# A change to a kernel

A Trainium2 kernel in Tile. Each change is traced through the code before it is run; then its result is given, and at the end why.

## The inputs

From the reference program:

~~~python
D_MODEL = 1024
BATCH = 1
SEQ = 512
DEPTH = 1
GRID_W = 64
CTX_LEN = 256
N_ADA = 6
HG_HEADS = 8
HG_DK = 128
HG_DV = 128
HG_CHUNK = 64
CONV_CH = 1024
CONV_K = 31
ATT_HEADS = 8
ATT_KV_HEADS = 4
ATT_GROUP = ATT_HEADS // ATT_KV_HEADS
HEAD_DIM = 128
ROPE_THETA = 10000.0
Q_BLOCK = 128
PEER_HEADS = 8
PEER_NKEYS = 128
PEER_EXPERTS = PEER_NKEYS * PEER_NKEYS
PEER_DQ = 256
PEER_TOPK = 16
PEER_BLOCK = 128
N_BRANCH = 3
EPS = 1e-6
ALPHA = (2 * DEPTH) ** 0.25
BETA = (8 * DEPTH) ** -0.25
IN_SPLITS = (
    ('hg_q', HG_HEADS * HG_DK),
    ('hg_f_fwd', HG_HEADS * HG_DK),
    ('hg_f_bwd', HG_HEADS * HG_DK),
    ('hg_i', HG_HEADS * HG_DV),
    ('hg_g', HG_HEADS * HG_DV),
    ('conv_glu', 2 * CONV_CH),
    ('att_q', ATT_HEADS * HEAD_DIM),
    ('att_k', ATT_KV_HEADS * HEAD_DIM),
    ('att_v', ATT_KV_HEADS * HEAD_DIM),
    ('merge_gate', N_BRANCH * D_MODEL),
)
IN_WIDTH = sum(w for _, w in IN_SPLITS)
_first_inputs = setup_inputs
~~~

The reference program's inputs, by name, type and shape:

~~~text
x: float32 [1, 512, 1024]
c: float32 [1, 1024]
ctx: float32 [1, 256, 1024]
c_ctx: float32 [1024]
w_ada: float32 [1, 1024, 6144]
b_ada: float32 [1, 6144]
w_in: float32 [1, 1024, 12288]
hg_lb_logits: float32 [1, 2, 1024]
hg_norm_g: float32 [1, 128]
w_hg_o: float32 [1, 1024, 1024]
conv_dw: float32 [1, 31, 1024]
conv_b: float32 [1, 1024]
conv_ln_g: float32 [1, 1024]
conv_ln_b: float32 [1, 1024]
w_conv_o: float32 [1, 1024, 1024]
att_qn_g: float32 [1, 128]
att_kn_g: float32 [1, 128]
w_att_o: float32 [1, 1024, 1024]
w_out: float32 [1, 1024, 1024]
ln1_g: float32 [1, 1024]
ln1_b: float32 [1, 1024]
peer_wq: float32 [1, 1024, 2048]
peer_k1: float32 [1, 128, 128]
peer_k2: float32 [1, 128, 128]
peer_u: float32 [1, 16384, 1024]
peer_v: float32 [1, 16384, 1024]
ln2_g: float32 [1, 1024]
ln2_b: float32 [1, 1024]
~~~

## The kernel

This version passes the check below. Parts that the changes do not touch are left out, as marked.

~~~python
from contextlib import ExitStack
import numpy as np
import concourse.bass as bass
import concourse.tile as tile
from concourse import mybir
from concourse.masks import make_identity
F32 = mybir.dt.float32
F32R = mybir.dt.float32r
I32 = mybir.dt.int32
U32 = mybir.dt.uint32
U8 = mybir.dt.uint8
BF16 = mybir.dt.bfloat16
F16 = mybir.dt.float16
GS = 2.0 ** 15
AF = mybir.ActivationFunctionType
ALU = mybir.AluOpType
AX = mybir.AxisListType
PSUM = bass.MemoryType.PSUM
T, TC, D, KT = 512, 256, 1024, 8
NB, NBC = T // 128, TC // 128
H = 8
NCAND = 50
TOPK = 16
EPS = 1e-6
ALPHA = 2 ** 0.25
TINY = float(np.finfo(np.float32).tiny)
LEVELS = (1, 2, 4, 8, 16, 32, 64)
Z_Q, Z_FF, Z_FB, Z_I, Z_G, Z_CA, Z_CG, Z_AQ, Z_AK, Z_AV, Z_MG = 0, 8, 16, 24, 32, 40, 48, 56, 64, 68, 72
# ... lines 29 to 31 left out
    def cols(w, n):
        w = w.reshape(KT, 128, w.shape[-1] // n, n)
        return np.ascontiguousarray(w.transpose(2, 1, 0, 3))
    def part(v):
        return np.ascontiguousarray(v.reshape(-1, 128).T)
# ... lines 37 to 78 left out
def body(tc, I, O):
    nc = tc.nc
    V, A, P, G = nc.vector, nc.scalar, nc.tensor, nc.gpsimd
    def dbg(name, src):
        if name in O:
            nc.sync.dma_start(O[name], src)
    def ap3(t, off, *dims):
        a = t[:]
        return bass.AP(tensor=a.tensor, offset=a.offset + off, ap=[list(a.ap[0])] + [list(d) for d in dims])
    def rowbc(src, n):
        return bass.AP(tensor=src.tensor, offset=src.offset, ap=[[0, 128], [1, n]])
    es = ExitStack()
    const = es.enter_context(tc.tile_pool(name="const", bufs=1))
    wes = ExitStack()
    wp = es.enter_context(tc.tile_pool(name="w", bufs=8))
    pms_ = ExitStack()
    pmm = pms_.enter_context(tc.tile_pool(name="pmm", bufs=3, space=PSUM))
    ident = const.tile([128, 128], F32, name="ident")
    make_identity(nc, ident)
    ones = const.tile([128, 1], F32, name="ones")
    V.memset(ones, 1.0)
    mhalf = const.tile([128, 8], F32, name="mhalf")
    V.memset(mhalf, -0.5)
    def wload(src, subs=(V, V), raw=None):
        raw = wp.tile([128, KT, 128], F32, name="wraw", bufs=3) if raw is None else raw
        nc.sync.dma_start(raw, src)
        his, los = [], []
        for i in range(2):
            r = raw[:, 4 * i:4 * i + 4, :]
            hi = wp.tile([128, 4, 128], F32R, name="whi")
            A.activation(hi, r, AF.Copy)
            lo = wp.tile([128, 4, 128], F32R, name="wlo")
            subs[i].tensor_sub(lo, r, hi.bitcast(F32))
            his.append(hi)
            los.append(lo)
        return his, los
    def split(hi, lo, src):
        A.activation(hi, src, AF.Copy)
        V.tensor_sub(lo, src, hi.bitcast(F32))
    def mm3(out, l, r, first, last):
        (lh, ll), (rh, rl) = l, r
        P.matmul(out, ll, rh, start=first, stop=False)
        P.matmul(out, lh, rl, start=False, stop=False)
        P.matmul(out, lh, rh, start=False, stop=last)
    def projT(out, w, x):
        for k in range(KT):
            mm3(out, [a[k // 4][:, k % 4, :] for a in w], [a[:, k, :] for a in x], k == 0, k == KT - 1)
    def pspow(out, ps, mul, tmp):
        V.tensor_scalar(tmp, ps, mul, EPS, op0=ALU.mult, op1=ALU.add)
        G.tensor_tensor(out, tmp, mhalf[:, :tmp.shape[-1]], op=ALU.pow)
    mod = const.tile([128, 48, 2], F32, name="mod")
    silc = const.tile([128, KT, 2], F32, name="silc")
    bada = const.tile([128, 48], F32, name="bada")
    cc = const.tile([128, KT, 2], F32, name="cc")
    nc.scalar.dma_start(cc, I['cc'])
    nc.scalar.dma_start(bada, I['b_ada'])
    A.activation(silc, cc, AF.Sigmoid)
    V.tensor_mul(silc, silc, cc)
    silp = const.tile([128, KT, 4], F32R, name="silp")
    V.tensor_copy(silp[:, :, 0:2], silc)
    V.tensor_sub(silp[:, :, 2:4], silc, silp[:, :, 0:2].bitcast(F32))
    comb = const.tile([128, 2], F32, name="comb")
    V.tensor_add(comb[:4, :], ident[:4, 0:2], ident[:4, 2:4])
    def ada_src(t, q_):
        return I['w_ada'][t, :, q_ * 2:q_ * 2 + 2, :].rearrange("p k (a e) -> p (k a) e", e=128)
    def ada(t, pool, row, rbufs, weights):
        ps = pmm.tile([128, 512], F32, name="mm")
        for q_ in range(4):
            his, los = weights(q_)
            for i in range(2):
                k = q_ * 2 + i
                hi, lo = [x[i].rearrange("p k e -> p (k e)") for x in (his, los)]
                P.matmul(ps[:4, :], silp[:, k, :], hi, start=k == 0, stop=False)
                P.matmul(ps[:2, :], silp[:, k, 0:2], lo, start=False, stop=k == KT - 1)
            if q_ < 3:
                yield
        row = pool.tile([128, 512], F32, name=row, bufs=rbufs)
        V.tensor_copy(row[:4, :], ps[:4, :])
        yield
        pt = pmm.tile([128, 4, 2], F32, name="mm")
        for i in range(4):
            P.matmul(pt[:, i, :], row[:4, i * 128:(i + 1) * 128], comb[:4, :], start=True, stop=True)
        V.tensor_tensor(mod[:, 4 * t:4 * t + 4, :], pt, bada[:, 4 * t:4 * t + 4, None].to_broadcast([128, 4, 2]), op=ALU.add)
        yield
    es1 = ExitStack()
    es2 = ExitStack()
    xp = es2.enter_context(tc.tile_pool(name="xp", bufs=1))
    xhl = [xp.tile([128, KT, T], F32R, name=n) for n in ("xh", "xl")]
    cxs = ExitStack()
    cx = cxs.enter_context(tc.tile_pool(name="cx", bufs=1))
    chl = [cx.tile([128, KT, TC], F32R, name=n) for n in ("ch", "cl")]
    css = ExitStack()
    cst = css.enter_context(tc.tile_pool(name="cst", bufs=1))
    masks = cst.tile([128, 7, 128], U8, name="masks")
    hgn = cst.tile([128, 1], F32, name="hgn")
    nc.scalar.dma_start(hgn, I['hg_g'])
    dw = cst.tile([128, KT, 31], F32, name="dw")
    nc.scalar.dma_start(dw, I['dw'])
    chan = {}
    for n in ('cb', 'clg', 'clb'):
        chan[n] = cst.tile([128, KT], F32, name=n)
        nc.scalar.dma_start(chan[n], I[n])
    hcs = ExitStack()
    hc = hcs.enter_context(tc.tile_pool(name="hc", bufs=1))
    og = hc.tile([128, H, T], F32, name="og")
    u = hc.tile([128, KT, T], F32, name="u")
    hs = ExitStack()
    hp = hs.enter_context(tc.tile_pool(name="hp", bufs=2))
    psc = hs.enter_context(tc.tile_pool(name="psc", bufs=2, space=PSUM))
    pms = hs.enter_context(tc.tile_pool(name="pms", bufs=3, space=PSUM))
    for half in range(2):
        ks = range(4 * half, 4 * half + 4)
        for t in (half, 2 + half):
            for _ in ada(t, hp, "sg", 2, lambda q_: wload(ada_src(t, q_), (V, V), hp.tile([128, KT, 128], F32, name=("F", "KS", "QP")[q_ % 3]))):
                pass
        V.tensor_scalar(mod[:, 8 + ks[0]:12 + ks[0], :], mod[:, 8 + ks[0]:12 + ks[0], :], 1.0, None, op0=ALU.add)
        for src, hl, j, n in (('xT', xhl, 0, T), ('cT', chl, 1, TC)):
            for k in ks:
                raw = hp.tile([128, T], F32, name="sg")
                nc.scalar.dma_start(raw[:, :n], I[src][:, k, :])
                xm = hp.tile([128, T], F32, name="KM")
                V.tensor_scalar(xm[:, :n], raw[:, :n], mod[:, 8 + k, j:j + 1], mod[:, k, j:j + 1], op0=ALU.mult, op1=ALU.add)
                split(hl[0][:, k, :], hl[1][:, k, :], xm[:, :n])
    mf = hp.tile([128, 7, 128], F32, name="F")
    nc.scalar.dma_start(mf, I['masks'])
    V.tensor_copy(masks, mf)
    lbl = cst.tile([128, 2, H], F32, name="lbl")
    nc.scalar.dma_start(lbl, I['lbl'])
    lbe = cst.tile([128, 2, H], F32, name="lbe")
    V.tensor_sub(lbe, lbl, lbl)
    A.activation(lbe, lbe, AF.Exp)
    lbp = cst.tile([128, 2, H], F32, name="lbp")
    V.reciprocal(lbp, lbe)
    V.tensor_mul(lbp, lbp, lbe)
    lb = cst.tile([128, 2, H], F32, name="lb")
    V.tensor_sub(lb, lbp, lbp)
    omlb = cst.tile([128, 2, H], F32, name="omlb")
    V.tensor_scalar(omlb, lb, -1.0, 1.0, op0=ALU.mult, op1=ALU.add)
    def gates(ps, h, d, f, k, n):
        s = hp.tile([128, T], F32, name="sg")
        A.activation(s[:, :n], ps, AF.Sigmoid)
        V.tensor_scalar(f, s[:, :n], omlb[:, d, h:h + 1], lb[:, d, h:h + 1], op0=ALU.mult, op1=ALU.add)
        V.tensor_scalar(f, f, TINY, None, op0=ALU.max)
        s = hp.tile([128, T], F32, name="sg")
        A.activation(s[:, :n], ps, AF.Sigmoid, scale=-1.0)
        V.tensor_scalar(k, s[:, :n], omlb[:, d, h:h + 1], None, op0=ALU.mult)
    def head(h, Vx, Vc):
        wq, wf, wb, wg = [wload(I['w_in'][z + h]) for z in (Z_Q, Z_FF, Z_FB, Z_G)]
        F = hp.tile([128, 2, T], F32, name="F")
        KS = hp.tile([128, 2, T], F32, name="KS")
        QP = hp.tile([128, 2, T], F32, name="QP")
        KT_ = hp.tile([128, 6, 128], F32, name="KTt")
        S = hp.tile([128, 2, NB, 128], F32, name="S")
        for d, w in ((0, wf), (1, wb)):
            ps = pmm.tile([128, T], F32, name="mm")
            projT(ps[:, :TC], w, chl)
            fc = hp.tile([128, TC], F32, name="fc")
            kc = hp.tile([128, TC], F32, name="kc")
            gates(ps[:, :TC], h, d, fc, kc, TC)
            sc = hp.tile([128, TC + 1], F32, name="scan")
            if d == 0:
                V.memset(sc[:, TC:TC + 1], 1.0)
                V.tensor_tensor_scan(ap3(sc, TC - 1, [-1, TC]), ap3(fc, TC - 1, [-1, TC]), ap3(fc, TC - 1, [-1, TC]),
                                     initial=1.0, op0=ALU.mult, op1=ALU.bypass)
                V.tensor_mul(kc, kc, sc[:, 1:])
            else:
                V.memset(sc[:, 0:1], 1.0)
                V.tensor_tensor_scan(sc[:, 1:], fc, fc, initial=1.0, op0=ALU.mult, op1=ALU.bypass)
                V.tensor_mul(kc, kc, sc[:, :TC])
            pt = pms.tile([128, NBC, 128], F32, name="ms")
            for b in range(NBC):
                P.transpose(pt[:, b, :], kc[:, b * 128:(b + 1) * 128], ident)
            kt = hp.tile([128, NBC, 128], F32, name="kct")
            A.activation(kt, pt, AF.Copy)
            ps = pms.tile([128, 128], F32, name="ms")
            for b in range(NBC):
                P.matmul(ps, kt[:, b, :], Vc[:, b, :], start=b == 0, stop=b == NBC - 1)
            V.tensor_copy(S[:, d, 0 if d == 0 else NB - 1, :], ps)
        for d, w in ((0, wf), (1, wb)):
            ps = pmm.tile([128, T], F32, name="mm")
            projT(ps, w, xhl)
            gates(ps, h, d, F[:, d, :], KS[:, d, :], T)
        ps = pmm.tile([128, T], F32, name="mm")
        projT(ps, wq, xhl)
        s = hp.tile([128, T], F32, name="sg")
        A.activation(s, ps, AF.Sigmoid)
        q = hp.tile([128, T], F32, name="q", bufs=1)
        V.tensor_mul(q, ps, s)
        for d in range(2):
            V.tensor_mul(QP[:, d, :], q, F[:, d, :])
        scT = hp.tile([128, NB, 128], F32, name="scT")
        KM = hp.tile([128, T], F32, name="KM")
        V.tensor_add(KM, KS[:, 0, :], KS[:, 1, :])
        ps = psc.tile([128, NB, 128], F32, name="sc")
# ... lines 273 to 276 left out
        for li, w_ in enumerate(LEVELS):
            n = T // w_
            KM = hp.tile([128, T], F32, name="KM")
            km4 = KM[:].rearrange("p (b x i) -> p b x i", x=2, i=w_)
            A.activation(km4, ap3(KS, 0, [2 * w_, n // 2], [T + w_, 2], [1, w_]), AF.Copy)
            ps = psc.tile([128, NB, 128], F32, name="sc")
# ... lines 283 to 290 left out
            nt = hp.tile([128, 2, n // 2], F32, name=f"tot{w_}", bufs=1)
            V.tensor_tensor(nt, ap3(tot, 0, [n, 2], [2, n // 2]), ap3(tot, 1, [n, 2], [2, n // 2]), op=ALU.mult)
            tot = nt
        for d in range(2):
            pt = pms.tile([128, 3, 128], F32, name="ms")
# ... lines 296 to 299 left out
        for d in range(2):
            for j in range(3):
                b = j if d == 0 else 3 - j
                nb = b + 1 if d == 0 else b - 1
                ps = pms.tile([128, 128], F32, name="ms")
                P.matmul(ps, KT_[:, 3 * d + b - d, :], Vx[:, b, :], start=True, stop=True)
                V.scalar_tensor_tensor(S[:, d, nb, :], S[:, d, b, :], tot[:, d, b:b + 1], ps, op0=ALU.mult, op1=ALU.add)
        oT = pms.tile([128, NB, 128], F32, name="ms")
# ... lines 308 to 312 left out
    def head_out(h, oT, wg):
        sq = hp.tile([128, T], F32, name="sg")
        A.activation(sq, oT, AF.Square)
        st = pms.tile([128, NB], F32, name="ms")
        for b in range(NB):
            P.matmul(st[:, b:b + 1], sq[:, b * 128:(b + 1) * 128], ones, start=True, stop=True)
        t1 = hp.tile([128, NB], F32, name="st1")
        rs = hp.tile([128, NB], F32, name="st2")
        pspow(rs, st, 1.0 / 128, t1)
        ps = pmm.tile([128, T], F32, name="mm")
        projT(ps, wg, xhl)
        s = hp.tile([128, T], F32, name="sg")
        A.activation(s, ps, AF.Sigmoid)
        V.scalar_tensor_tensor(s, ps, hgn, s, op0=ALU.mult, op1=ALU.mult)
        V.tensor_mul(s, oT, s)
        bc = pms.tile([128, NB, 128], F32, name="ms")
# ... lines 329 to 331 left out
    def conv(j):
        wg, wa = [wload(I['w_in'][z + j]) for z in (Z_CG, Z_CA)]
        ps = pmm.tile([128, T], F32, name="mm")
        projT(ps, wg, xhl)
        s = hp.tile([128, T], F32, name="sg")
        A.activation(s, ps, AF.Sigmoid)
        up = hp.tile([128, T + 30], F32, name="up")
        V.memset(up[:, :15], 0.0)
        V.memset(up[:, T + 15:], 0.0)
        ps = pmm.tile([128, T], F32, name="mm")
        projT(ps, wa, xhl)
        V.tensor_mul(up[:, 15:15 + T], ps, s)
        acc = u[:, j, :]
# ... lines 345 to 347 left out
    for h in range(H):
        w = wload(I['w_in'][Z_I + h])
        Vt = []
        for x, n in ((xhl, NB), (chl, NBC)):
            ps = pmm.tile([128, T], F32, name="mm")
            projT(ps[:, :n * 128], w, x)
            iT = hp.tile([128, T], F32, name="sg")
            A.activation(iT[:, :n * 128], ps[:, :n * 128], AF.Copy)
            pt = pms.tile([128, n, 128], F32, name="ms")
            for b in range(n):
                P.transpose(pt[:, b, :], iT[:, b * 128:(b + 1) * 128], ident)
            v = hp.tile([128, n, 128], F32, name=f"V{n}")
            A.activation(v, pt, AF.Copy)
            Vt.append(v)
        st = head(h, *Vt)
        conv(h)
        head_out(h, *st)
    hs.close()
    dbg('og', og)
    dbg('u', u)
    mx = ExitStack()
    mixp = mx.enter_context(tc.tile_pool(name="mixp", bufs=1, side="right"))
    mix = mixp.tile([128, KT, T], F32, name="mix")
    def merge(i, ohl, wname, pool, tmp="ms"):
        for j in range(KT):
            w = wload(I['w_in'][Z_MG + 8 * i + j])
            ps = pmm.tile([128, T], F32, name="mm")
            projT(ps, w, xhl)
            s = pool.tile([128, T], F32, name=tmp, bufs=2)
            A.activation(s, ps, AF.Sigmoid)
            w = wload(I[wname][j])
            ps = pmm.tile([128, T], F32, name="mm")
            projT(ps, w, ohl)
            if i == 0:
                V.tensor_mul(mix[:, j, :], ps, s)
            else:
                V.tensor_mul(s, ps, s)
                G.tensor_add(mix[:, j, :], mix[:, j, :], s)
    ms = ExitStack()
    mp = ms.enter_context(tc.tile_pool(name="mp", bufs=1))
    pst = ms.enter_context(tc.tile_pool(name="pst", bufs=2, space=PSUM))
    ohl = [mp.tile([128, KT, T], F32R, name=n) for n in ("ohi", "olo")]
    for j in range(KT):
        split(ohl[0][:, j, :], ohl[1][:, j, :], og[:, j, :])
    merge(0, ohl, 'w_hg_o', mp)
    def chan_mean(src, scale):
        st = pst.tile([128, NB], F32, name="st")
        for b in range(NB):
            for j in range(KT):
                P.matmul(st[:, b:b + 1], src[:, j, b * 128:(b + 1) * 128], ones, start=j == 0, stop=j == KT - 1)
        return st
    def bcast(cols):
        bc = pst.tile([128, NB, 128], F32, name="bc")
        for b in range(NB):
            P.matmul(bc[:, b, :], cols[:, b:b + 1].to_broadcast([128, 128]), ident, start=True, stop=True)
        return bc
    st = chan_mean(u, None)
    mu = mp.tile([128, NB], F32, name="mu")
    V.tensor_scalar(mu, st, 1.0 / D, None, op0=ALU.mult)
    bc = bcast(mu)
    sq = mp.tile([128, KT, T], F32, name="sq")
# ... lines 409 to 412 left out
    t1 = mp.tile([128, NB], F32, name="lt")
    rs = mp.tile([128, NB], F32, name="lrs")
    pspow(rs, st, 1.0 / D, t1)
    bc = bcast(rs)
    ohl = [mp.tile([128, KT, T], F32R, name=n) for n in ("ohi", "olo")]
    for j in range(KT):
# ... lines 419 to 421 left out
        s = mp.tile([128, T], F32, name="ms", bufs=2)
        A.activation(s, uj, AF.Sigmoid)
        V.tensor_mul(uj, uj, s)
        split(ohl[0][:, j, :], ohl[1][:, j, :], uj)
    merge(1, ohl, 'w_conv_o', mp)
    ms.close()
    hcs.close()
    css.close()
    pms_.close()
    oats = ExitStack()
    oat = oats.enter_context(tc.tile_pool(name="oat", bufs=1)).tile([128, H, T], F32, name="oat")
    ats = ExitStack()
    pmm = ats.enter_context(tc.tile_pool(name="pmm", bufs=2, space=PSUM))
    ap_ = ats.enter_context(tc.tile_pool(name="ap", bufs=2))
    pss = ats.enter_context(tc.tile_pool(name="pss", bufs=2, space=PSUM))
    ppt = ats.enter_context(tc.tile_pool(name="ppt", bufs=2, space=PSUM))
    cosT = ap_.tile([128, T], F32, name="cosT", bufs=1)
    sinT = ap_.tile([128, T], F32, name="sinT", bufs=1)
    swap = ap_.tile([128, 128], F32, name="swap", bufs=1)
    qng = ap_.tile([128, 2], F32, name="qng", bufs=1)
    for t_, n in ((cosT, 'cosT'), (sinT, 'sinT'), (swap, 'swap')):
        nc.scalar.dma_start(t_, I[n])
    nc.scalar.dma_start(qng[:, 0:1], I['att_qn_g'].rearrange("o d -> d o"))
    nc.scalar.dma_start(qng[:, 1:2], I['att_kn_g'].rearrange("o d -> d o"))
    identr = ap_.tile([128, 128], F32R, name="identr", bufs=1)
    V.tensor_copy(identr, ident)
    SC = 128 ** -0.5
    def square(ps, n):
        sq = ap_.tile([128, T], F32, name="asq", bufs=3)
        A.activation(sq[:, :n * 128], ps[:, :n * 128], AF.Square)
        return sq
    def stat(sq, n):
        st = pmm.tile([128, NB], F32, name="mm")
        for b in range(n):
            P.matmul(st[:, b:b + 1], sq[:, b * 128:(b + 1) * 128], ones, start=True, stop=True)
        t1 = ap_.tile([128, NB], F32, name="at", bufs=2)
        rs = ap_.tile([128, NB], F32, name="ars", bufs=5)
        pspow(rs[:, :n], st[:, :n], 1.0 / 128, t1[:, :n])
        return rs
    def rope(out, zg):
        rot = pmm.tile([128, T], F32, name="mm")
        P.matmul(rot, swap, zg, start=True, stop=True)
        r = ap_.tile([128, T], F32, name="asq", bufs=3)
        V.tensor_mul(r, rot, sinT)
        V.tensor_mul(out, zg, cosT)
        V.tensor_add(out, out, r)
    def bcast1(cols, n):
        bc = pmm.tile([128, NB, 128], F32, name="mm")
        for b in range(n):
            P.matmul(bc[:, b, :], cols[:, b:b + 1].to_broadcast([128, 128]), ident, start=True, stop=True)
        return bc[:].rearrange("p b t -> p (b t)")
    NS = NB + NBC
    ET = mybir.EngineType
    manual = {ET.PE, ET.DVE, ET.Activation, ET.Pool}
    order = ExitStack()
    order.enter_context(tc.manual_schedule(engines=manual))
    todo, ready = [], []
    ADA = {0: [4], 1: [5], 2: [6], 3: [7, 8, 9, 10, 11]}
    def want(z, *more):
        todo.extend([(I['w_in'][z], (G, G)) if isinstance(z, int) else (ada_src(z[0], q_), (G, G)) for z in (z,) + more
                     for q_ in range(1 if isinstance(z, int) else 4)])
    want(Z_AK, Z_AQ, Z_AV, Z_AQ + 1)
    for g in range(3):
        want((ADA[g][0],), Z_AK + g + 1, Z_AQ + 2 * g + 2, Z_AV + g + 1, Z_AQ + 2 * g + 3)
    want(*[(t,) for t in ADA[3]])
    def fetch_next(n=3):
        if todo and len(ready) < n:
            ready.append(wload(*todo.pop(0)))
    def feed():
        fetch_next(1)
        return ready.pop(0)
    kTs, Vas = {}, {}
    qT = [ap_.tile([128, T], F32R, name=n, bufs=1) for n in ("qh", "ql")]
    PT = [ap_.tile([128, NS, T], F32R, name=n, bufs=1) for n in ("PTh", "PTl")]
    SEG = ((xhl, NB, 0), (chl, NBC, NB))
    def key(g):
        kT = kTs[g] = [ap_.tile([128, T + TC], F32R, name=n) for n in ("kh", "kl")]
        w = feed()
        zs = []
        for x, n, o_ in SEG:
            ps = pmm.tile([128, T], F32, name="mm")
            for k in range(KT):
                mm3(ps[:, :n * 128], [a[k // 4][:, k % 4, :] for a in w], [a[:, k, :] for a in x], k == 0, k == KT - 1)
                if k == 3 and n == NB:
                    yield
            zg = ap_.tile([128, T], F32, name="zg", bufs=3)
            A.activation(zg[:, :n * 128], ps[:, :n * 128], AF.Copy, scale=qng[:, 1:2])
            zs.append((zg, square(ps, n)))
            yield
        rss = [stat(sq, n) for (x, n, o_), (zg, sq) in zip(SEG, zs)]
        yield
        for (x, n, o_), (zg, sq), rs in zip(SEG, zs, rss):
            k_ = ap_.tile([128, T], F32, name="qT", bufs=2)[:, :n * 128]
            if n == NB:
                rope(k_, zg)
                V.tensor_mul(k_, k_, bcast1(rs, n))
            else:
                V.tensor_mul(k_, zg[:, :n * 128], bcast1(rs, n)[:, :n * 128])
            sl = slice(o_ * 128, (o_ + n) * 128)
            split(kT[0][:, sl], kT[1][:, sl], k_)
            yield
    def value(g):
        Va = Vas[g] = [ap_.tile([128, NS, 128], F32R, name=n) for n in ("vh", "vl")]
        w = feed()
        vs = []
        for x, n, o_ in SEG:
            ps = pmm.tile([128, T], F32, name="mm")
            for k in range(KT):
                mm3(ps[:, :n * 128], [a[k // 4][:, k % 4, :] for a in w], [a[:, k, :] for a in x], k == 0, k == KT - 1)
                if k == 3 and n == NB:
                    yield
            vT = ap_.tile([128, T], F32, name="zg", bufs=3)
            A.activation(vT[:, :n * 128], ps[:, :n * 128], AF.Copy)
            vs.append(vT)
            yield
        for (x, n, o_), vT in zip(SEG, vs):
            pt = pmm.tile([128, NB, 128], F32, name="mm")
            for b in range(n):
                P.transpose(pt[:, b, :], vT[:, b * 128:(b + 1) * 128], ident)
            split(Va[0][:, o_:o_ + n, :], Va[1][:, o_:o_ + n, :], pt[:, :n, :])
            yield
    qs = {}
    def query(h):
        w = feed()
        ps = pmm.tile([128, T], F32, name="mm")
        for k in range(KT):
            mm3(ps, [a[k // 4][:, k % 4, :] for a in w], [a[:, k, :] for a in xhl], k == 0, k == KT - 1)
            if k % 2 and k < KT - 1:
                yield
        zg = ap_.tile([128, T], F32, name="zg", bufs=3)
        A.activation(zg, ps, AF.Copy, scale=qng[:, 0:1])
        sq = square(ps, NB)
        yield
        rs = stat(sq, NB)
        V.tensor_scalar(rs, rs, SC, None, op0=ALU.mult)
        yield
        qt = ap_.tile([128, T], F32, name="qT", bufs=2)
        rope(qt, zg)
        qs[h] = rs, qt
        yield
    def begin(h):
        split(qT[0], qT[1], qs[h][1])
    pb, sb = {}, {}
    def scores(h, b):
        S = sb[b] = pss.tile([128, T + TC], F32, name="S")
        for sl in (slice(0, T), slice(T, T + TC)):
            mm3(S[:, sl], [t_[:, b * 128:(b + 1) * 128] for t_ in qT], [t_[:, sl] for t_ in kTs[h // 2]], True, True)
    def softmax(h, b):
        rs = qs[h][0]
        S = sb.pop(b)
        m = ap_.tile([128, 1], F32, name="smax")
        V.tensor_reduce(m, S, axis=AX.X, op=ALU.max)
        V.tensor_scalar(m, m, rs[:, b:b + 1], -1.0, op0=ALU.mult, op1=ALU.mult)
        p_ = ap_.tile([128, T + TC], F32, name="P")
        sm = ap_.tile([128, 1], F32, name="ssum")
        A.activation(p_, S, AF.Exp, scale=rs[:, b:b + 1], bias=m, accum_out=sm)
        pb[b] = p_, sm
    def norm(h, b):
        p_, sm = pb[b]
        V.reciprocal(sm, sm)
        V.tensor_scalar(p_, p_, sm, None, op0=ALU.mult)
    def turn(b):
        p_ = pb.pop(b)[0]
        for q_ in range(2):
            pt = ppt.tile([128, 3, 128], F32, name="pt")
            for j in range(3):
                c = q_ * 3 + j
                P.transpose(pt[:, j, :], p_[:, c * 128:(c + 1) * 128], ident)
            o_ = [t_[:, q_ * 3:q_ * 3 + 3, b * 128:(b + 1) * 128] for t_ in PT]
            split(o_[0], o_[1], pt)
    def out(h):
        ps = pmm.tile([128, T], F32, name="mm")
        for s_ in range(NS):
            mm3(ps, [t_[:, s_, :] for t_ in Vas[h // 2]], [t_[:, s_, :] for t_ in PT], s_ == 0, s_ == NS - 1)
        A.activation(oat[:, h, :], ps, AF.Copy)
    def run(*gens):
        for g in gens:
            for _ in g:
                pass
    def go(*gens):
        for g in gens:
            next(g, None)
    def slot(n, early=(), late=(), end=(), pre=()):
        h, b = divmod(n, NB)
        if n + 1 < NB * H:
            softmax(*divmod(n + 1, NB))
        go(*pre)
        if n + 2 < NB * H:
            scores(*divmod(n + 2, NB))
        fetch_next()
        norm(h, b)
        if b == 0 and h:
            out(h - 1)
        go(*early)
        fetch_next()
        turn(b)
        go(*late)
        fetch_next()
        go(*end)
    def do(f, *x):
        f(*x)
        yield
    def adas(g):
        for t in ADA[g]:
            yield from ada(t, ap_, "asq", 3, lambda q_: feed())
    for _ in range(3):
        fetch_next()
    k_, qa, v_, qb = key(0), query(0), value(0), query(1)
    go(k_, k_, k_)
    fetch_next()
    go(qa, k_, qa, k_, qa, k_, qa)
    fetch_next()
    go(v_, qa, v_, qa)
    begin(0)
    go(v_)
    fetch_next()
    scores(0, 0)
    go(v_, qb, v_)
    softmax(0, 0)
    scores(0, 1)
    go(qb)
    for g in range(4):
        n = 8 * g
        a_ = adas(g)
        slot(n, (), (qb, qb))
        slot(n + 1, (qb, a_), (qb, a_), (do(begin, 2 * g + 1),))
        if g == 3:
            for i in range(2, 8):
                if i == 6:
                    order.close()
                slot(n + i, (a_,), (a_, a_), (), (a_,))
            run(a_)
            break
        k_, qa, v_ = key(g + 1), query(2 * g + 2), value(g + 1)
        slot(n + 2, (k_, a_), (k_,), (), (a_, a_))
        slot(n + 3, (k_,), (qa, qa))
        slot(n + 4, (), (qa, k_, qa))
        slot(n + 5, (qa, k_), (k_, qa, v_), (do(begin, 2 * g + 2),))
        qb = query(2 * g + 3)
        slot(n + 6, (v_,), (qb,), (), (v_,))
        slot(n + 7, (qb, v_), (v_,))
    out(H - 1)
    V.tensor_scalar(mod[:, 32:40, :], mod[:, 32:40, :], 1.0, None, op0=ALU.add)
    ats.close()
    pmm = wes.enter_context(tc.tile_pool(name="pmm", bufs=3, space=PSUM))
    m2s = ExitStack()
    m2 = m2s.enter_context(tc.tile_pool(name="m2", bufs=1))
    ohl = [m2.tile([128, KT, T], F32R, name=n) for n in ("ohi", "olo")]
    for j in range(KT):
        split(ohl[0][:, j, :], ohl[1][:, j, :], oat[:, j, :])
    merge(2, ohl, 'w_att_o', m2)
    m2s.close()
    oats.close()
    cxs.close()
    es2.close()
    dbg('mix', mix)
    ths = ExitStack()
    thp = ths.enter_context(tc.tile_pool(name="thp", bufs=1))
    thl = [thp.tile([128, KT, T], F32R, name=n) for n in ("th", "tl")]
    ops = ExitStack()
    op = ops.enter_context(tc.tile_pool(name="op", bufs=2))
    x1 = op.tile([128, NB, D], F32, name="x1", bufs=1)
    ptr = ops.enter_context(tc.tile_pool(name="ptr", bufs=3, space=PSUM))
    ohl = [op.tile([128, KT, T], F32R, name=n, bufs=1) for n in ("ohi", "olo")]
    for j in range(KT):
        split(ohl[0][:, j, :], ohl[1][:, j, :], mix[:, j, :])
    mx.close()
    x1p = es1.enter_context(tc.tile_pool(name="x1p", bufs=1, side="right"))
    thd = [x1p.tile([128, KT, T - 128], F32R, name=n) for n in ("thd", "tld")]
    ttok = x1p.tile([128, D], F32, name="ttok")
    x1d = tc.dram_tile([NB, 128, D], F32, name="x1d")
    lnr = [op.tile([128, D], F32, name=n, bufs=1) for n in ("l1g", "l1b")]
    nc.scalar.dma_start(lnr[0], rowbc(I['ln1_g'], D))
    nc.scalar.dma_start(lnr[1], rowbc(I['ln1_b'], D))
    for j in range(KT):
        w = wload(I['w_out'][j])
        ps = pmm.tile([128, T], F32, name="mm")
        projT(ps, w, ohl)
        xr = op.tile([128, T], F32, name="xr")
        nc.scalar.dma_start(xr, I['xT'][:, j, :])
        A.activation(xr, xr, AF.Copy, scale=ALPHA)
        y = op.tile([128, T], F32, name="y")
        V.scalar_tensor_tensor(y, ps, mod[:, 16 + j, 0:1], xr, op0=ALU.mult, op1=ALU.add)
        pt = ptr.tile([128, NB, 128], F32, name="pt")
        for b in range(NB):
            P.transpose(pt[:, b, :], y[:, b * 128:(b + 1) * 128], ident)
        A.activation(x1[:, :, j * 128:(j + 1) * 128], pt, AF.Copy)
    def layer_norm(xb, g_, b_, pool):
        st = pool.tile([128, 2, 6], F32, name="bst")
        for i in range(2):
            V.bn_stats(st[:, i, :], xb[:, i * 512:(i + 1) * 512])
        mv = pool.tile([128, 2], F32, name="bmv")
        V.bn_aggr(mv, st)
        rs = pool.tile([128, 1], F32, name="brs")
        pspow(rs, mv[:, 1:2], 1.0, mv[:, 1:2])
        V.tensor_scalar(xb, xb, mv[:, 0:1], rs, op0=ALU.subtract, op1=ALU.mult)
        V.tensor_mul(xb, xb, g_)
        V.tensor_add(xb, xb, b_)
    for b in range(NB):
        xb = x1[:, b, :]
        layer_norm(xb, lnr[0], lnr[1], op)
        nc.scalar.dma_start(x1d[b], xb)
        for q_ in range(2):
            pt = ptr.tile([128, NB, 128], F32, name="pt")
            for i in range(4):
                j = q_ * 4 + i
                P.transpose(pt[:, i, :], xb[:, j * 128:(j + 1) * 128], ident)
            tf = op.tile([128, 4, 128], F32, name="tf")
            for i in range(4):
                j = q_ * 4 + i
                V.tensor_scalar(tf[:, i, :], pt[:, i, :], mod[:, 32 + j, 0:1], mod[:, 24 + j, 0:1], op0=ALU.mult, op1=ALU.add)
            sl = (slice(None), slice(q_ * 4, q_ * 4 + 4), slice(b * 128, b * 128 + 128))
            split(thl[0][sl], thl[1][sl], tf)
            if b == 0:
                pt = ptr.tile([128, NB, 128], F32, name="pt")
                for i in range(4):
                    P.transpose(pt[:, i, :], tf[:, i, :], ident)
                A.activation(ttok[:, q_ * 512:(q_ + 1) * 512], pt, AF.Copy)
    dbg('x1', x1)
    dbg('ttok', ttok)
    ops.close()
    NS_ = H * TOPK
    TD = T - 128
    HI = 32
    GT = 8
    NA = 28
    NEG = -3.0e38
    order = ExitStack()
    order.enter_context(tc.manual_schedule(engines=manual))
    gap = es1.enter_context(tc.tile_pool(name="gap", bufs=1, side="right"))
    tks = ExitStack()
    tk = tks.enter_context(tc.tile_pool(name="tk", bufs=2))
    psk = tks.enter_context(tc.tile_pool(name="psk", bufs=4, space=PSUM))
    io8 = gap.tile([128, 128, GT], F16, name="io8")
    arun = gap.tile([128, HI, TD], F32, name="gt")
    exf = tk.tile([128, NB, H, TOPK], F32, name="exf", bufs=1)
    gat = tk.tile([128, NB, H, TOPK], F32, name="gat", bufs=1)
    keys = tk.tile([128, 2, 128], F32, name="keys", bufs=1)
    nc.sync.dma_start(keys, I['k12T'])
    iraw = tk.tile([128, 128], F32, name="iraw", bufs=1)
    nc.sync.dma_start(iraw, I['iota'])
    iotaf = tk.tile([128, NCAND, TOPK], F32, name="eq", bufs=4)
    nc.sync.dma_start(iotaf, I['iotac'].rearrange("p (c k) -> p c k", k=TOPK))
    iotac = tk.tile([128, NCAND, TOPK], BF16, name="iotac", bufs=1)
    vrows = I['v'].rearrange("(a b) d -> a b d", b=128)
    UV = {}
    def fetch(item):
        kind, i = item
        src = {'q': I['wq'], 'u': I['uT'], 'v': None}[kind]
        src = vrows[:, i, :] if kind == 'v' else src[i]
        if kind != 'q':
            src = src.rearrange("p (k e) -> p k e", e=128)
        UV[item] = wload(src, SUBS[kind])
    def activations(pool, name, i2, dst):
        ps = pool.tile([128, TD], F32, name=name)
        projT(ps, UV.pop(('u', i2)), thd)
        A.activation(dst, ps, AF.Gelu_apprx_tanh)
    AHEAD = [1, 3, 5]
    items = []
    for h in range(H):
        items += [('q', 2 * h), ('q', 2 * h + 1)]
        if h in AHEAD:
            items += [('u', AHEAD.index(h))]
    items += [('u', i) for i in range(len(AHEAD), NA)]
    SUBS = {'q': (G, G), 'u': (G, G)}
    pos = [0, 0]
    def ahead(n):
        while pos[0] < min(pos[1] + n, len(items)):
            fetch(items[pos[0]])
            pos[0] += 1
    late = []
    def next_item(pool, name):
        if pos[1] == len(items):
            return
        ahead(3)
# ... lines 797 to 800 left out
        else:
            ps = pool.tile([128, T], F32, name=name)
            projT(ps, UV.pop((kind, i)), thl)
            qT = tk.tile([128, T], F32, name="pq")
            A.activation(qT, ps, AF.Copy)
        while late:
            late.pop()()
        if kind == 'q':
            def scores():
                sc = psk.tile([128, NB, 128], F32, name="sk")
                for b in range(NB):
                    P.matmul(sc[:, b, :], qT[:, b * 128:(b + 1) * 128], keys[:, i % 2, :], start=True, stop=True)
                score[i] = sc
            late.append(scores)
    score = {}
    ahead(2)
# ... lines 817 to 821 left out
    def equal(h, b, cf, pay):
        eb = tk.tile([128, NCAND, TOPK], BF16, name="eb", bufs=4)
        V.tensor_tensor(eb, iotac, cf[:, b:b + 1, :].to_broadcast([128, NCAND, TOPK]), op=ALU.is_equal)
        return h, b, eb, pay
    def pick(h, b, eb, pay):
        eq = tk.tile([128, NCAND, TOPK], F32, name="eq", bufs=4)
        G.tensor_tensor(eq, eb, pay[:, b, :, None].to_broadcast([128, NCAND, TOPK]), op=ALU.mult)
        return h, b, eq
    def total(h, b, eq):
        if b % 2:
            V.tensor_reduce(exf[:, b, h, :], eq[:].rearrange("p c k -> p k c"), axis=AX.X, op=ALU.add)
        else:
            for k in range(TOPK):
                ej = tk.tile([128, NCAND], F32, name="ej")
                A.activation(ej, eq[:, :, k], AF.Copy, accum_out=exf[:, b, h, k:k + 1])
    stage = [[], [], []]
    def decodes():
        new, stage[0] = stage[0][:2], stage[0][2:]
        for x in stage[2]:
            total(*x)
        stage[2] = [pick(*x) for x in stage[1]]
        stage[1] = [equal(*x) for x in new]
    def best(a_, i_, src, wk):
        R = range(NB)
        for b in R:
            V.max(a_[:, b, :8], src[:, b, :])
        for b in R:
            V.max_index(i_[:, b, :8], a_[:, b, :8], src[:, b, :])
        for b in R:
            V.match_replace(out=wk[:, b, :], in_to_replace=a_[:, b, :8], in_values=src[:, b, :], imm_value=NEG)
        for b in R:
            V.max(a_[:, b, 8:], wk[:, b, :])
        for b in R:
            V.max_index(i_[:, b, 8:], a_[:, b, 8:], wk[:, b, :])
    def best_keys(h, s_, vv, ix):
        wk = tk.tile([128, NB, 128], F32, name="wk", bufs=1)
        best(vv[:, s_], ix[:, s_], score.pop(2 * h + s_), wk)
    next_item(pmm, "mm")
    for h in range(H):
        vv = tk.tile([128, 2, NB, TOPK], F32, name="vv")
        ii = tk.tile([128, 2, NB, TOPK], F32, name="ii")
        ix = tk.tile([128, 2, NB, TOPK], U32, name="ix")
        next_item(pmm, "mm")
        best_keys(h, 0, vv, ix)
        decodes()
        for _ in range(2 if h in AHEAD else 1):
            next_item(pmm, "mm")
        best_keys(h, 1, vv, ix)
        decodes()
        V.tensor_copy(ii, ix)
        V.tensor_scalar(ii[:, 0], ii[:, 0], 128.0, None, op0=ALU.mult)
        cand = tk.tile([128, NB, NCAND], F32, name="cand")
        pay = tk.tile([128, NB, NCAND], F32, name="pay")
# ... lines 875 to 883 left out
        ci = tk.tile([128, NB, TOPK], U32, name="ci")
        best(top, ci, cand, cand)
        cf = tk.tile([128, NB, TOPK], BF16, name="cf")
        V.tensor_copy(cf, ci)
        stage[0] += [(h, b, cf, pay) for b in range(NB)]
    TR = [3, 2, 2, 2]
    for n in TR[:2]:
        for _ in range(n):
            next_item(pmm, "mm")
        decodes()
    sm = tk.tile([128, NB, H], F32, name="gsum", bufs=1)
# ... lines 895 to 897 left out
    V.tensor_reduce(sm, gat, axis=AX.X, op=ALU.add)
    V.reciprocal(sm, sm)
    V.tensor_tensor(gat, gat, sm[:, :, :, None].to_broadcast([128, NB, H, TOPK]), op=ALU.mult)
    for n in TR[2:]:
        for _ in range(n):
            next_item(pmm, "mm")
        decodes()
    dbg('exf', exf)
    dbg('gat', gat)
    idx0 = x1p.tile([128, NS_], I32, name="idx0")
    g0 = x1p.tile([128, NS_], F32, name="g0")
    islot = x1p.tile([128, 2, TD], F16, name="islot")
    gslot = x1p.tile([128, 2, TD], F16, name="gslot")
    ei = tk.tile([128, NB - 1, NS_], I32, name="ei", bufs=1)
    V.tensor_copy(ei, exf[:, 1:].rearrange("p b h k -> p b (h k)"))
    e2 = tk.tile([128, 2, NB - 1, NS_], I32, name="e2", bufs=1)
    V.tensor_scalar(e2[:, 0], ei, 7, None, op0=ALU.logical_shift_right)
    V.tensor_scalar(e2[:, 1], ei, 127, None, op0=ALU.bitwise_and)
    ef = tk.tile([128, 2, NB - 1, NS_], F32, name="ef", bufs=1)
    V.tensor_copy(ef, e2)
    for b in range(1, NB):
        pt = psk.tile([128, 3, 128], F32, name="sk")
# ... lines 920 to 924 left out
        gr = tk.tile([128, 128], F32, name="gr")
# ... lines 926 to 929 left out
    V.tensor_copy(g0, gat[:, 0].rearrange("p h k -> p (h k)"))
    tks.close()
    ths.close()
    pes = ExitStack()
    pp = pes.enter_context(tc.tile_pool(name="pp", bufs=2))
    pgs = ExitStack()
    pg = pgs.enter_context(tc.tile_pool(name="pg", bufs=2, space=PSUM))
    ysb = pp.tile([128, D], F32, name="ysb", bufs=1)
    act = pp.tile([128, NS_], F32, name="act", bufs=1)
    class Gates:
        def __init__(self, c, gt, t0, pool):
            self.c, self.gt, self.t0, self.pool, self.ops = c, gt, t0, pool, []
        def onehots(self, u_):
            t1, c = self.t0 + u_ * GT, self.c
            o1 = pp.tile([128, 128, GT], F16, name="o1")
            V.tensor_tensor(o1, io8, islot[:, 0:1, t1:t1 + GT].to_broadcast([128, 128, GT]), op=ALU.is_equal)
            o2 = pp.tile([128, HI, GT], F16, name="o2", bufs=1)
            V.tensor_tensor(o2, io8[:, c * HI:(c + 1) * HI, :], islot[:, 1:2, t1:t1 + GT].to_broadcast([128, HI, GT]),
                            op=ALU.is_equal)
            o3 = pp.tile([128, 2, HI, GT], F16, name="o3")
            V.tensor_tensor(o3, o2[:, None].to_broadcast([128, 2, HI, GT]),
                            gslot[:, :, None, t1:t1 + GT].to_broadcast([128, 2, HI, GT]), op=ALU.mult)
            self.ops.append((o1, o3))
        def products(self, u_):
            if u_ == 0:
                self.ps = self.pool.tile([128, 2 * GT, HI], F32, name="pa")
            o1, o3 = self.ops[u_]
            for i in range(GT):
                for j in range(2):
                    P.matmul(self.ps[:, u_ * GT + i, :], o1[:, :, i], o3[:, j, :, i], start=j == 0, stop=j == 1)
        def copy(self):
            o = self.gt[:, :, self.t0:self.t0 + 2 * GT].rearrange("p i t -> p t i")
            A.activation(o, self.ps, AF.Copy, scale=1.0 / GS)
    steps = TD // (2 * GT)
    def gate_steps(c, pool):
        gt = gap.tile([128, HI, TD], F32, name="gt") if c % 2 else pp.tile([128, HI, TD], F32, name="gt", bufs=1)
        return gt, [Gates(c, gt, 2 * GT * i, pool) for i in range(steps)]
    gt0, build = gate_steps(0, pg)
    def parts():
        while pos[1] < len(items):
# ... lines 970 to 972 left out
            ps = pmm.tile([128, T], F32, name="mm")
            w = UV.pop(('u', i2))
            for k in range(KT):
                mm3(ps[:, :TD], [a[k // 4][:, k % 4, :] for a in w], [a[:, k, :] for a in thd], k == 0, k == KT - 1)
                if k % 2 and k < KT - 1:
                    yield
            A.activation(arun[:, i2, :], ps[:, :TD], AF.Gelu_apprx_tanh)
            yield
    run = parts()
    for x in build:
        for u_ in range(2):
            x.onehots(u_)
            next(run, None)
            x.products(u_)
        x.copy()
    SUBS.update(u=(V, V), v=(V, G))
    ph = {}
    def halves(i2, a_):
        ph[i2] = [pp.tile([128, TD], F32R, name=n) for n in ("ph", "pl")]
        split(ph[i2][0], ph[i2][1], a_)
    def gate(i0, i1):
        V.tensor_mul(gt0[:, i0:i1, :], gt0[:, i0:i1, :], arun[:, i0:i1, :])
# ... lines 995 to 998 left out
    fetch(('v', 1))
    for _ in run:
        pass
    pgs.close()
    wes.close()
    pacc = pes.enter_context(tc.tile_pool(name="pacc", bufs=1, space=PSUM))
    pa = pes.enter_context(tc.tile_pool(name="pa", bufs=2, space=PSUM))
    acc = [pacc.tile([128, 512], F32, name=f"acc{i}") for i in range(2 * (NB - 1))]
    rows = {}
    def row(n):
        if n < 2 * NS_:
            r = pp.tile([128, D], F32, name="raw", bufs=3)
            G.indirect_dma_start(out=r, out_offset=None, in_=I['u'] if n < NS_ else I['v'],
                                 in_offset=bass.IndirectOffsetOnAxis(ap=idx0[:, n % NS_:n % NS_ + 1], axis=0))
            rows[n] = r
# ... lines 1014 to 1016 left out
    def gather_step():
# ... lines 1018 to 1026 left out
        elif s_ == 0:
            V.tensor_scalar(ysb, r, act[:, 0:1], None, op0=ALU.mult)
        else:
            V.scalar_tensor_tensor(ysb, r, act[:, s_:s_ + 1], ysb, op0=ALU.mult, op1=ALU.add)
        row(n + 3 - 1)
        gathered[0] += 1
    NT = 128
    chunk = {0: gt0}
    gates = {}
    budget = [2.7 if i < NA else 4.9 for i in range(NT)]
    GC = 25
    rho = (3 * GC + NS_ * 2.4) / sum(budget) * 1.03
    spent = [0.0, 0.0]
    begun, copies = [], []
    def products():
        while begun:
            x = begun.pop(0)
            x.products(0)
            x.products(1)
            copies.append(x)
    def flush():
        while copies:
            copies.pop(0).copy()
    def gate_step():
        products()
        x = build.pop(0)
        x.onehots(0)
        x.onehots(1)
        begun.append(x)
    for i in range(NT):
        c = i // HI
        if i % HI == 0 and c + 1 < NT // HI:
            chunk[c + 1], build = gate_steps(c + 1, pa)
            built = 0
        spent[0] += budget[i]
        todo = []
        if c + 1 < NT // HI:
            S0 = 0 if c else (NA + 3) // 4
            cb = budget[c * HI:(c + 1) * HI]
            want = min(1.0, sum(cb[S0:i % HI + 1]) / sum(cb[S0:HI - 2])) * steps
# ... lines 1067 to 1075 left out
        def some(n):
            for f in todo[:n]:
                f()
            del todo[:n]
        n = i + 1
        if NA <= n < NT:
            if n + 1 < NT:
                fetch(('u', n + 1))
            a_ = pp.tile([128, TD], F32, name="a")
            ps = pa.tile([128, TD], F32, name="pa")
# ... lines 1086 to 1113 left out
    fin = pp.tile([128, HI, TD], F32, name="gt", bufs=1)[:].rearrange("p i t -> p (i t)")
# ... lines 1115 to 1118 left out
    for q_ in range(2):
        ps = pa.tile([128, 4, 128], F32, name="pa")
# ... lines 1121 to 1123 left out
    for b in range(NB):
        xb, y = fin[3 + b], fin[7 + b]
        nc.sync.dma_start(xb, x1d[b])
        st = pp.tile([128, 2, 6], F32, name="bst")
# ... lines 1128 to 1132 left out
        mv = pp.tile([128, 2], F32, name="bmv")
        V.bn_aggr(mv, st)
        rs = pp.tile([128, 1], F32, name="brs")
# ... lines 1136 to 1146 left out
def kernel(**inputs):
# ... lines 1148 to 1150 left out
    arrays, I = {}, {}
    for name, a in host_layout(inputs).items():
        arrays[f"in_{name}_dram"] = a
        I[name] = nc.dram_tensor(f"in_{name}_dram", a.shape, mybir.dt.from_np(a.dtype), kind="ExternalInput").ap()
    out = nc.dram_tensor("out_0_dram", (NB, 128, D), F32, kind="ExternalOutput").ap()
# ... lines 1156 to 1160 left out
~~~

## The check

Each version is built for the chip and then run in the instruction-level simulator with its race detector on. The run must end, and the outputs must be finite and agree with the reference within bounds. A version can fail by a data race, a semaphore race, a deadlock, NaN or inf, wrong values, a read of memory that it has not written, or a refusal by the build. The simulator fills memory that was never written with NaN and refuses most reads of bytes that still belong to an earlier tile. Tile gives a tile its slot at its first write; tiles of one tag take their slots in the order in which the code first writes them, while other ready work may be reordered; a deadlock over slots is found when the kernel is built.

## Change 1, to the kernel above

~~~diff
--- before.py
+++ after.py
@@ -476,14 +476,15 @@
     order = ExitStack()
     order.enter_context(tc.manual_schedule(engines=manual))
     todo, ready = [], []
-    ADA = {0: [4], 1: [5], 2: [6], 3: [7, 8, 9, 10, 11]}
-    def want(z, *more):
-        todo.extend([(I['w_in'][z], (G, G)) if isinstance(z, int) else (ada_src(z[0], q_), (G, G)) for z in (z,) + more
-                     for q_ in range(1 if isinstance(z, int) else 4)])
+    ADA = {0: [4], 1: [5], 2: [6], 3: [7], 4: [8, 9]}
+    def want(*zs):
+        todo.extend([(I['w_in'][z], (G, G)) if isinstance(z, int) else (ada_src(z[0], q_), (G, G)) if isinstance(z, tuple) and len(z) == 1 and isinstance(z[0], int) else (z[0], (G, G)) if isinstance(z, tuple) else (z, (V, V))
+                     for z in zs for q_ in range(4 if isinstance(z, tuple) and isinstance(z[0], int) else 1)])
     want(Z_AK, Z_AQ, Z_AV, Z_AQ + 1)
     for g in range(3):
         want((ADA[g][0],), Z_AK + g + 1, Z_AQ + 2 * g + 2, Z_AV + g + 1, Z_AQ + 2 * g + 3)
     want(*[(t,) for t in ADA[3]])
+    want(*[Z_MG + 16 + j for j in range(KT)])
     def fetch_next(n=3):
         if todo and len(ready) < n:
             ready.append(wload(*todo.pop(0)))
@@ -618,6 +619,9 @@
         go(*late)
         fetch_next()
         go(*end)
+    def chain(gens):
+        for g in gens:
+            yield from g
     def do(f, *x):
         f(*x)
         yield
@@ -640,17 +644,35 @@
     softmax(0, 0)
     scores(0, 1)
     go(qb)
+    sg = []
+    def mgate(j):
+        w = feed()
+        ps = pmm.tile([128, T], F32, name="mm")
+        for k in range(KT):
+            mm3(ps, [a[k // 4][:, k % 4, :] for a in w], [a[:, k, :] for a in xhl], k == 0, k == KT - 1)
+            if k % 2 and k < KT - 1:
+                yield
+        s = ap_.tile([128, T], F32, name=("zg", "qT", "asq")[j % 3 if j < 6 else (0, 2)[j - 6]], bufs=(3, 2, 3)[j % 3 if j < 6 else (0, 2)[j - 6]])
+        A.activation(s, ps, AF.Sigmoid)
+        sg.append(s)
+        yield
+    ohl = ([None] * KT, [None] * KT)
     for g in range(4):
         n = 8 * g
         a_ = adas(g)
         slot(n, (), (qb, qb))
         slot(n + 1, (qb, a_), (qb, a_), (do(begin, 2 * g + 1),))
         if g == 3:
+            m_ = chain([mgate(j) for j in range(KT)])
+            for h in range(2):
+                for i, nm in ((0, "kh"), (1, "kl")) if h == 0 else ((0, "vh"), (1, "vl")):
+                    t_ = ap_.tile([128, T + TC] if h == 0 else [128, NS, 128], F32R, name=nm)
+                    ohl[i][h] = t_[:, :T] if h == 0 else t_[:, :NB, :].rearrange("p n e -> p (n e)")
             for i in range(2, 8):
-                if i == 6:
-                    order.close()
-                slot(n + i, (a_,), (a_, a_), (), (a_,))
-            run(a_)
+                slot(n + i, (m_, m_), (m_, m_), (), (a_, a_) if i == 2 else (a_, m_) if i == 3 else (m_, m_))
+            for h in range(2):
+                split(ohl[0][h], ohl[1][h], oat[:, h, :])
+            run(a_, m_)
             break
         k_, qa, v_ = key(g + 1), query(2 * g + 2), value(g + 1)
         slot(n + 2, (k_, a_), (k_,), (), (a_, a_))
@@ -660,18 +682,34 @@
         qb = query(2 * g + 3)
         slot(n + 6, (v_,), (qb,), (), (v_,))
         slot(n + 7, (qb, v_), (v_,))
+    a_ = adas(4)
+    want(*[x for j in range(4) for x in (I['w_att_o'][2 * j], (ada_src(8 + j // 2, 2 * j % 4),), (ada_src(8 + j // 2, 2 * j % 4 + 1),), I['w_att_o'][2 * j + 1])])
     out(H - 1)
+    fetch_next()
+    fetch_next()
     V.tensor_scalar(mod[:, 32:40, :], mod[:, 32:40, :], 1.0, None, op0=ALU.add)
+    PT = [ap_.tile([128, NS, T], F32R, name=n, bufs=1) for n in ("PTh", "PTl")]
+    for h in range(2, H):
+        for i in range(2):
+            ohl[i][h] = PT[i][:, h - 2, :]
+        split(ohl[0][h], ohl[1][h], oat[:, h, :])
+    for j in range(KT):
+        if j % 2:
+            go(a_, a_)
+            if j % 4 == 3:
+                go(a_)
+        w = feed()
+        ps = pmm.tile([128, T], F32, name="mm")
+        for k in range(KT):
+            mm3(ps, [a[k // 4][:, k % 4, :] for a in w], [a[k] for a in ohl], k == 0, k == KT - 1)
+            if k % 2 == 1:
+                fetch_next()
+        V.tensor_mul(sg[j], ps, sg[j])
+        G.tensor_add(mix[:, j, :], mix[:, j, :], sg[j])
+    order.close()
     ats.close()
+    oats.close()
     pmm = wes.enter_context(tc.tile_pool(name="pmm", bufs=3, space=PSUM))
-    m2s = ExitStack()
-    m2 = m2s.enter_context(tc.tile_pool(name="m2", bufs=1))
-    ohl = [m2.tile([128, KT, T], F32R, name=n) for n in ("ohi", "olo")]
-    for j in range(KT):
-        split(ohl[0][:, j, :], ohl[1][:, j, :], oat[:, j, :])
-    merge(2, ohl, 'w_att_o', m2)
-    m2s.close()
-    oats.close()
     cxs.close()
     es2.close()
     dbg('mix', mix)
@@ -693,6 +731,7 @@
     lnr = [op.tile([128, D], F32, name=n, bufs=1) for n in ("l1g", "l1b")]
     nc.scalar.dma_start(lnr[0], rowbc(I['ln1_g'], D))
     nc.scalar.dma_start(lnr[1], rowbc(I['ln1_b'], D))
+    late = [ada(t, op, "xr", 2, lambda q_, t=t: wload(ada_src(t, q_))) for t in (10, 11)]
     for j in range(KT):
         w = wload(I['w_out'][j])
         ps = pmm.tile([128, T], F32, name="mm")
@@ -719,6 +758,8 @@
         V.tensor_add(xb, xb, b_)
     for b in range(NB):
         xb = x1[:, b, :]
+        for _ in range(3 - b % 2):
+            next(late[b // 2])
         layer_norm(xb, lnr[0], lnr[1], op)
         nc.scalar.dma_start(x1d[b], xb)
         for q_ in range(2):
~~~

### Trace

1. Hunks in order.
- `ADA`/`want`: groups become 3:[7] and 4:[8, 9]. `want` takes ints, int tuples, AP tuples and bare APs. Eight `Z_MG + 16 + j` weights are queued.
- `chain`: concatenates generators.
- `mgate`: takes "mm" PSUM and keeps eight sigmoid tiles under tags zg, qT, asq.
- g == 3: new kh/kl/vh/vl tiles for heads 0 and 1, new slot arguments, `order.close()` moved later.
- After the loop: `a_ = adas(4)`, a new `want`, a second PTh/PTl pair for heads 2 to 7, a projection loop, `G.tensor_add` into mix. The m2 pool and `merge(2, ...)` go.
- Output projection part: `late` holds ada 10 and 11, stepped in the layer-norm loop with tag "xr".

2. Does the weight queue match its consumers in g == 3? `slot(n, early, late, end, pre)` makes the fourth tuple `pre`. Slot 25 takes ada 7 q0 and q1. Slot 26 has `pre=(a_, a_)`, which takes q2, q3 and writes the row. Only then do `m_` steps feed MG 0. Slot 27's `pre` runs ada 7's last part and one `m_`. The order of `todo`, ada 7 q0..q3 then MG 0..7, holds.

3. Do the gates finish? `mgate` yields at k = 1, 3, 5 and at its end, so eight gates have 32 yields. Slots give 4, then 1 + 4, then 6 times 4, which is 33. `run(a_, m_)` closes the rest, and `sg` has eight entries.

4. Can the kept tiles run out of slots? The index gives zg, qT, asq, zg, qT, asq, zg, asq for j = 0..7: zg 3 of 3, qT 2 of 2, asq 3 of 3. Query 7's last qT reader is `begin(7)` at the end of slot 25, before gate 1 writes its qT tile. The ada row also uses asq. Ada 8's row comes at j = 3, after `G.tensor_add` of j = 2 released `sg[2]`. Ada 9's row comes at j = 7, with ada 8's row long released. No cycle.

5. PSUM "mm", two slots. In slots 26 to 31 an unfinished gate holds one and `out(6)` takes the other at slot 28. In the final loop the ada ps opened at j = 1 stays until the row copy at j = 3, and the projections use the other slot, freed by each `V.tensor_mul(sg[j], ps, sg[j])`. The ada `pt` at j = 3 follows the release by the row copy. This closes.

6. Weight slots: 8 whi and 8 wlo tiles are four loads. One load in use plus `len(ready) < 3` before a fetch gives at most four. At j = 1 three feeds empty `ready` of its three, and the fetches at k = 1, 3, 5 refill it.

7. Final queue: att0, ada8 q0, q1, att1, att2, ada8 q2, q3, att3, and the same with ada 9 for att4 to att7. Consumption at j = 0: att0. At j = 1, `go(a_, a_)` takes q0, q1, then att1. j = 2: att2. j = 3: q2, then q3 and the row, `go(a_)` writes mod, then att3. At j = 5 the next step ends ada 8 and begins ada 9 in the same `next`. At j = 7 ada 9 writes mod. Weights match.

8. Are the attention halves written before they are read? Heads 0 and 1 go to new kh/kl/vh/vl tiles with two slots each. The third group's tiles are finished by `out(5)` at slot 24, and the last group's stay in the other slot. The splits come after slot 31. Heads 2 to 7 use `PT[i][:, h - 2, :]`, indices 0 to 5 of 6, after `out(H - 1)` read the old PT. Each slice is [128, 512] F32R, a legal moving operand, with `split` as its writer. The add into mix is SBUF only, which GpSimd may do; the PSUM read is on VectorE.

9. Who writes mod columns 32 to 39, and when? `ada(t)` writes `mod[:, 4 * t:4 * t + 4, :]`, so t = 8 writes 32..35 and t = 9 writes 36..39. Before the change both were in `ADA[3]`, exhausted by `run(a_)`. Now `ADA[3]` is [7], which reaches only 28..31. Printed earlier calls use t = 0..3 and 4..6. `a_ = adas(4)` only creates a generator and executes nothing. The sequence is then `out(H - 1)`, two `fetch_next()` calls, and
`V.tensor_scalar(mod[:, 32:40, :], mod[:, 32:40, :], 1.0, None, op0=ALU.add)`.
The first `next` on that generator is in the loop at j = 1. Its mod writes come at j = 3 and j = 7.

10. Could the scheduler move the writes ahead of the read? The DVE is inside `manual_schedule`, since `order.close()` now follows the loop, and the writes follow in program order with a write-after-read dependency. So VectorE reads 8 columns by 2 values per partition that nothing wrote. `mod` is in the first pool, `const`, whose other tiles have their own addresses; no whole-tile memset of `mod` is printed. The simulator has NaN there. The instruction adds 1 to NaN and stores it.

11. What follows if that read were tolerated? Ada 8 and 9 overwrite the columns with the raw scale, and no printed line adds 1 afterwards. The line for `tf` multiplies by `mod[:, 32 + j, 0:1]`, so the modulated tokens would use scale instead of 1 + scale. That is a second, later consequence: wrong values.

12. Ada 10 and 11: three nexts at b = 0 and two at b = 1 are the five yields, likewise at b = 2, 3. They write mod 40..47, and the printed lines before that do not read those columns. "xr" has the row's shape [128, 512]. `ada` uses the reopened three-slot pmm, as closures look the name up at call time.

13. Weighing: queues, tags and PSUM slots close, so neither a deadlock nor a refusal follows from the printed lines. The certain fault is the +1 that stayed in place while its producers moved behind it. It is met first as a read of never-written SBUF. The NaN it makes is the same event under another name, and the missing +1 comes after. The forecast is an uninitialised read.

Verdict before the run: it reads memory that it has not written, or goes out of bounds (chance of passing: 3 in 100).

### Result

The version read memory that it had not written, or went out of bounds.

~~~text
RuntimeError: Attempt to read data for sbuf tensor mod_73 (id: 9) accessed memory that's uninitialized
~~~

## Trying a fix

Step 9 found this fault: the read of `mod_73` in the message fits `V.tensor_scalar(mod[:, 32:40, :], ...)`, which stayed before the first `next` on `adas(4)`. A repair can put the add after `ada` 9 writes at j = 7 and before `tf` reads; the end of the projection loop does both.

~~~diff
--- before.py
+++ after.py
@@ -688,5 +688,4 @@
     fetch_next()
     fetch_next()
-    V.tensor_scalar(mod[:, 32:40, :], mod[:, 32:40, :], 1.0, None, op0=ALU.add)
     PT = [ap_.tile([128, NS, T], F32R, name=n, bufs=1) for n in ("PTh", "PTl")]
     for h in range(2, H):
@@ -707,4 +706,5 @@
         V.tensor_mul(sg[j], ps, sg[j])
         G.tensor_add(mix[:, j, :], mix[:, j, :], sg[j])
+    V.tensor_scalar(mod[:, 32:40, :], mod[:, 32:40, :], 1.0, None, op0=ALU.add)
     order.close()
     ats.close()
~~~

The loop makes ten `next` calls, 2 + 3 + 2 + 3, which match the five yields each of `ada` 8 and 9, so columns 32 to 39 are all written before the moved add. It takes no new tile and follows its producers on VectorE, so it adds no slot cycle. The remaining risk is a fault that the early stop hid, such as one in a later step with `ada` 10 and 11. Chance of passing: 86 in 100.

The patched version passed the check.

The pass confirms that the moved add cures the fault: columns 32 to 39 are written before it and still get their + 1 before the `tf` line reads them. It adds no order beyond that need and gives up no part of the change. The two hunks were only tested together, and the patched version was not run on a chip. No other printed place shows the same slip.

## Why change 1 failed

A generator's body runs only when it is stepped; that is Python. The check refuses an unwritten read such as this one by VectorE. Before the change, `ADA[3]` held 8 and 9, and `run(a_)` stepped them to their end ahead of the add.

A chip would be harmed too (not run): the early sum would be overwritten by the raw values, so the `tf` line would multiply by scale instead of 1 + scale.

The trace in hindsight. The forecast was right. Step 9 decided it: "`a_ = adas(4)` only creates a generator and executes nothing", with `ADA[3]` reaching only columns 28..31. Step 10 ruled out a reordering, but its end does not fit the message, nor does "The NaN it makes" in step 13: the simulator refused the read, so no sum with NaN was stored. These counts hold when recounted: 33 `m_` steps against 32 yields, tags 3, 2 and 3, five yields per ada, writes at j = 3 and j = 7. The missing + 1 of step 11 is a second consequence of the same placement; the patched version does not have it. The error itself settles the read of `mod` and, as it came in the simulator, that this version was built, so without a deadlock over slots. The pass of the patched version, which differs only in where the add stands, supports the closings on queue order, slots and PSUM in steps 2 to 8 and 12 as far as the check goes, and says nothing of a chip.

To carry over. When work is moved into a lazily stepped generator, find the `next` that performs each write and check that every in-place update of those columns, such as a + 1, stands after it. Creating the generator writes nothing.
